# A change to a kernel

A Trainium2 kernel in raw Bass. Each change is traced through the code before it is run; then its result is given, and at the end why.

## The inputs

From the reference program:

~~~python
D_MODEL = 1024
BATCH = 1
SEQ = 256
DEPTH = 4
CHUNK = 64
N_MIXERS = 3
EPS = 1e-6
POOL_WINDOWS = (2, 4, 8, 16)
N_POOL_GROUPS = len(POOL_WINDOWS)
POOL_GROUP = D_MODEL // N_POOL_GROUPS
SB_HEAD_DIM = 64
SB_HEADS = D_MODEL // SB_HEAD_DIM
Q_BLOCK = 128
S5_GROUP = 16
S5_GROUPS = D_MODEL // S5_GROUP
S5_STATE = 64
S5_DT_MIN = 1e-3
S5_DT_MAX = 1e-1
MEM_LEN = 256
XA_HEADS = 4
XA_HEAD_DIM = D_MODEL // XA_HEADS
D_FF = ((8 * D_MODEL // 3 + 127) // 128) * 128
CONV_WIDTH = 3
N_POOL_LAYERS = (DEPTH + 2) // 3
N_SB_LAYERS = (DEPTH + 1) // 3
N_S5_LAYERS = DEPTH // 3
DEPTH_2 = 2
HEAD_DIM = 64
N_HEADS_MOBA = 6
N_HEADS_MLA = 4
N_HEADS_FOX = 6
MOBA_BLOCK = 256
MOBA_TOPK = 3
MOBA_Q_BLOCK = 32
MLA_Q_RANK = 256
MLA_KV_RANK = 128
MLA_NOPE_DIM = 64
MLA_ROPE_DIM = 32
MLA_V_DIM = 64
MLA_QK_DIM = MLA_NOPE_DIM + MLA_ROPE_DIM
ROPE_THETA = 10000.0
T5_BUCKETS = 32
T5_MAX_DIST = 1024
D_FF_2 = 2816
NORM_EPS = 1e-6
NEG_INF = -1e30
W_MOBA = N_HEADS_MOBA * HEAD_DIM
def setup_inputs(seed=0):
    out = dict(first_inputs(seed))
    for name, value in second_inputs(seed + 1).items():
        if name != "x":
            out[name + "_2"] = value
    return out
def setup_inputs(seed=0):
    import zlib
    import numpy as np
    out = dict(_drawn_inputs(seed))
    spreads = {}
    factors = {'s5_a_re': 64.0,
     's5_a_im': 2.756,
     's5_log_dt': 2.783,
     's5_b_re': 13.924,
     's5_b_im': 12.478,
     's5_c_re': 11.343,
     's5_c_im': 13.002,
     'xa_norm_g': 8.0,
     'mem_norm_g': 6.261,
     'conv_b_2': 4.804}
    for name, (base, spread) in spreads.items():
        noise = np.random.default_rng([zlib.crc32(name.encode()), seed]).standard_normal(out[name].shape)
        drawn = base * np.exp(spread * noise) if base else spread * noise
        out[name] = __import__('jax').numpy.asarray(drawn.astype(out[name].dtype))
    for name, factor in factors.items():
        out[name] = (out[name] * factor).astype(out[name].dtype)
    return out
~~~

## The kernel

This version passes the check below. Parts that the changes do not touch are left out, as marked.

~~~python
import math
from contextlib import ExitStack
import numpy as np
import concourse.bass as bass
from concourse import mybir
ALU = mybir.AluOpType
ACT = mybir.ActivationFunctionType
F32 = mybir.dt.float32
F32R = mybir.dt.float32r
I32 = mybir.dt.int32
BF16 = mybir.dt.bfloat16
AX = mybir.AxisListType.X
P = 128
T = 256
D = 1024
KT = D // P
F = 2816
FT = F // P
UW = 2048
RING = 3
EPS = 1e-6
NEG = -1e30
MAGIC = 12582912.0
# ... lines 24 to 30 stand in the diff
MIXERS = ("pool", "stick", "s5", "pool")
MIXER_UNITS = {"pool": 1, "stick": 16, "s5": 8, "hybrid": 17}
# ... lines 33 to 53 left out
        self.unit = 0
        self.part = 0
        self.evac = 0
        self.bank = [0] * RING
        self.xpair = 0
        self.sq = 0
        self.added = 0
# ... lines 61 to 75 left out
class Group:
    def __init__(self, kind, first, n, par, o0, heads=None, bias=None, decay=None):
        self.kind, self.first, self.n, self.par, self.o0 = kind, first, n, par, o0
# ... lines 79 to 84 stand in the diff
    return g.kind == "xa" or i % 2 == 1
# ... lines 86 to 95 left out
def program(pool, stick, s5, cross, ffn, hybrid):
    out = []
    for l, kind in enumerate(MIXERS):
        out += [(f"{kind}{l}", {"pool": pool, "stick": stick, "s5": s5}[kind]), (f"cross{l}", cross), (f"ffn{l}", ffn)]
# ... lines 100 to 108 stand in the diff
    with ctx:
        def sb(name, shape, dt=F32):
            return ctx.enter_context(nc.sbuf_tensor(name, shape, dt))
        def sem(name):
            return ctx.enter_context(nc.semaphore(name))
        raw = [sb(f"raw{i}", [P, UW]) for i in range(RING)]
        whi = [sb(f"whi{i}", [P, UW], F32R) for i in range(RING)]
        wlo = [sb(f"wlo{i}", [P, UW], F32R) for i in range(RING)]
        xhi, xlo = sb("xhi", [P, KT, T], F32R), sb("xlo", [P, KT, T], F32R)
        ohi, olo = sb("ohi", [P, KT, T], F32R), sb("olo", [P, KT, T], F32R)
        mhi, mlo = sb("mhi", [P, KT, T], F32R), sb("mlo", [P, KT, T], F32R)
        hhi, hlo = sb("hhi", [P, 4, T], F32R), sb("hlo", [P, 4, T], F32R)
        res = sb("res", [P, KT, T])
        sq = sb("sq", [P, KT, T])
        hn = sb("hn", [P, KT, T])
# ... lines 124 to 129 left out
        rbm = sb("rbm", [P, T])
        rbq = sb("rbq", [P, 2, T])
        rt = sb("rt", [P, 4])
        rtm = sb("rtm", [P, 4])
# ... lines 134 to 137 left out
        gtmp = sb("gtmp", [P, 2, 32 * 8])
# ... lines 139 to 145 left out
        stat = ctx.enter_context(nc.psum_tensor("stat", [P, 2, T], F32))
        sbank = [abank[0], abank[1]]
        tbank, obank = abank[2], abank[3]
        def flat(ap):
            return ap.rearrange("p a b -> p (a b)")
# ... lines 151 to 159 left out
        cq, ck, ks = (p_sb[i].rearrange("p (a t) -> p a t", a=2) for i in range(3))
# ... lines 161 to 190 left out
        def pc(name, i=0):
            return par[:, PV[name] + i:PV[name] + i + 1]
# ... lines 193 to 198 left out
        w_lo_p = sem("w_lo_p")
        unit_done = sem("unit_done")
        part_done = sem("part_done")
        evac = sem("evac")
        x_hi, x_lo = sem("x_hi"), sem("x_lo")
        m_hi, m_lo = sem("m_hi"), sem("m_lo")
        squared = sem("squared")
        added = sem("added")
# ... lines 207 to 231 left out
        moba_ps = sem("moba_ps")
        moba_sb = sem("moba_sb")
# ... lines 234 to 236 left out
        table = sem("table")
# ... lines 238 to 256 left out
        moba_tab, moba_dist = scr[0:33, 3072:3840], scr[0:33, 3840:4224]
        moba_rows = [flat(hn)[:, 3 * P * i:3 * P * i + 3 * P] for i in range(5)] + [scr[:, 4224:4608]]
# ... lines 259 to 277 left out
        def _(pe):
# ... lines 279 to 305 left out
            def project(src, by_token=False, fresh=None, per=2, between=None, nslots=2):
                u, s = m.unit, m.unit % RING
                xh, xl = {"x": (xhi, xlo), "o": (ohi, olo), "m": (mhi, mlo)}[src]
                start_unit(u, free(s))
                for kt in range(KT):
                    if fresh is not None and kt % per == 0:
                        pe.wait_ge(fresh[0], fresh[1] + kt // per + 1)
                    mm = tiles(s, kt, xh, xl, by_token, kt == 0, kt == KT - 1)
                    if kt == KT - 1:
                        mm.then_inc(unit_done, 1)
                    if between and (kt + 1) % (KT // nslots) == 0:
                        between((kt + 1) // (KT // nslots) - 1)
                m.took()
            def project_out(g):
                u0 = m.unit
                for j in range(3):
                    s = (u0 + j) % RING
                    start_unit(u0 + j, free(s))
                    if j == 0:
                        pe.wait_ge(o_lo, m.o)
                    for kt in range(6):
                        tiles(s, kt, ohi, olo, False, kt == 0, False)
                        if kt % 3 == 2:
                            attend(g, 2 * j + kt // 3, 5)
                pe.wait_ge(o_lo, m.o)
                for j in range(3):
                    s = (u0 + j) % RING
                    for kt in (6, 7):
                        mm = tiles(s, kt, ohi, olo, False, False, kt == 7)
                    mm.then_inc(unit_done, 1)
                    m.took()
                project("o")
# ... lines 338 to 344 left out
            def norm_sums():
                m.sq += 4
                m.added += 1
                pe.wait_ge(added, m.added)
                if m.norm:
                    pe.wait_ge(rb_ok, m.norm)
                sums([range(1)])
            def norm_spread(n=1):
                m.norm += 1
                pe.wait_ge(diag_ok, m.norm)
                for c in range(n):
                    for tt in range(2):
                        mm = pe.matmul(stat[:, c, tt * P:tt * P + P], ones[:], diag[:, 2 * c + tt, :],
                                       start=True, stop=True)
                mm.then_inc(spread, 1)
# ... lines 360 to 408 left out
            def value(g, i):
                a = g.first + i
                kind, hd = g.heads[i]
# ... lines 412 to 429 left out
            def attend(g, slot, last):
                between_heads(g, slot, last, score, None, turn, value)
# ... lines 432 to 449 stand in the diff
                for hd in range(4):
                    g = Group("xa", m.head, 1, hd % 2, 2 * hd)
# ... lines 452 to 472 stand in the diff
                        for kt in range(2):
                            c = kt * D + mt * P
# ... lines 475 to 477 left out
            def ffn():
# ... lines 479 to 501 left out
                for b, mm in down((u0 + FFN_UNITS - 1) % RING, 0):
# ... lines 503 to 511 stand in the diff
                    pe.wait_ge(o_lo, m.o + g + 1)
                    for i in range(2):
                        for kt in range(2):
                            c = (2 * g + kt) * 256 + i * P
                            mm = three(abank[g][:, i, :], s, slice(c, c + P), ohi[:, 2 * g + kt, :],
                                       olo[:, 2 * g + kt, :], kt == 0 and i == 0, kt == 1)
                    mm.then_inc(unit_done if g == 3 else part_done, 1)
                m.o += 4
                m.unit += 1
                m.evac += 4
            def stick():
                pend = None
                for gi in range(4):
                    g = Group("stick", m.head, 4, gi % 2, 2 * gi)
                    for n in range(3):
                        project("x", n == 2, fresh=(x_lo, m.xpair) if gi == 0 and n == 0 else None,
                                between=(lambda c, n=n: attend(pend, 2 * n + c, 5)))
# ... lines 529 to 533 left out
                    pend = g
# ... lines 535 to 574 left out
            def hybrid(l):
# ... lines 576 to 581 left out
                for n in range(3):
                    project("x", n == 2)
                    if n == 0:
                        m.sq += 1
                        pe.wait_ge(squared, m.sq)
# ... lines 587 to 624 left out
            norm_sums()
            norm_spread()
# ... lines 627 to 633 stand in the diff
                    m.evac += 4
        @block.scalar
        def _(act):
            m = Marks()
            own = [0]
            def settle(ins):
                own[0] += 1
                ins.then_inc(own_a, 1)
                act.wait_ge(own_a, own[0])
            def hi(u):
                for v in m.splits(u, n_units):
                    act.wait_ge(raw_in[v % RING], 16 * (v // RING + 1))
                    if v >= RING:
                        act.wait_ge(unit_done, v - (RING - 1))
                    act.activation(whi[v % RING][:], raw[v % RING][:], ACT.Copy).then_inc(w_hi, 1)
            def hi_loop(t, u):
                act.wait_ge(raw_in[u % RING], t * 32 + 16 * (u // RING + 1))
                act.wait_ge(unit_done, t * 6 + (u - (RING - 1)))
                act.activation(whi[u % RING][:], raw[u % RING][:], ACT.Copy).then_inc(w_hi, 1)
            def squares(src, j):
                act.activation(sq[:, 2 * j:2 * j + 2, :], src[:, 2 * j:2 * j + 2, :], ACT.Square)\
                   .then_inc(squared, 1)
# ... lines 656 to 669 left out
            def memory(l):
                act.wait_ge(mem_in, 16 * (l + 1))
                for k in range(KT):
                    ins = act.activation(mhi[:, k, :], hn[:, k, :], ACT.Identity, scale=pc(f"mem{l}", k), bias=0.0)
                ins.then_inc(m_hi, 1)
            def score(g, i):
                a = g.first + i
                kind, _ = g.heads[i]
# ... lines 678 to 682 left out
                for qt in range(2):
                    if kind == "xa":
                        src, dst, sc = flat(sbank[a % 2])[:, qt * T:qt * T + T], pr[:, qt * T:qt * T + T], 1 / 16
                    else:
                        src = dst = pr[:, 0:P] if qt == 0 else pr[:, P:3 * P]
# ... lines 688 to 691 left out
            def turn(g, i):
# ... lines 693 to 697 left out
                act.activation(pt_sb[a % 2][:, 0:w], flat(tbank)[:, 0:w], ACT.Copy,
                               scale=0.5 if g.kind == "stick" else 1.0).then_inc(pt_ok, 1)
            def value(g, i):
# ... lines 701 to 704 left out
                if g.kind == "xa":
                    act.activation(ohi[:, k:k + 2, :], obank[:], ACT.Copy).then_inc(o_hi, 1)
                else:
                    act.activation(ohi[:, k, :], obank[:, 0, :], ACT.Copy).then_inc(o_hi, 1)
            def attend(g, slot, last):
                between_heads(g, slot, last, score, None, turn, value)
                if g is not None and slot == last:
                    m.o += g.outputs
            def project_out(g, after):
                u0 = m.unit
                hi(u0 + 2)
                for slot in range(6):
                    attend(g, slot, 5)
                hi(u0 + 3)
                after(0)
                after(1)
                hi(u0 + 4)
                after(2)
                hi(u0 + 5)
                after(3)
                m.unit += 4
                m.evac += 4
            def advance(n=1):
                for _ in range(n):
                    hi(m.unit + 2)
                    m.unit += 1
# ... lines 731 to 741 stand in the diff
                    act.activation(s5p(6), s5p(4), ACT.Exp).then_inc(s5_a, 1)
# ... lines 743 to 752 stand in the diff
                    act.dma_start(scratch[5], moba_rows[5]).then_inc(moba_out, 16)
            def cross(l):
                pend = None
# ... lines 756 to 764 stand in the diff
                        m.evac += 1
                    if hd == 0:
# ... lines 767 to 772 stand in the diff
                act.activation(t_sb[j % 2], c_sb[j % 2][:, 1, :], fn).then_inc(gated, 1)
            def gated_hi(j, t=0):
                act.wait_ge(prod, t * 4 + (m.tile + j + 1))
                act.activation(hhi[:, j % 4, :], hf_sb[j % 2], ACT.Copy).then_inc(h_hi, 1)
            def ffn(st, last=None, gain=None, gelu=False):
                u0 = m.unit
                fn = ACT.Gelu_apprx_tanh if gelu else ACT.Silu
# ... lines 780 to 785 stand in the diff
                    act.dma_start(pinv, invcnt).then_inc(extra_in, 16)
                hi(u0 + 2)
                hi(u0 + 3)
                norm()
                gate(0, fn)
                hi(u0 + 4)
# ... lines 792 to 797 stand in the diff
# ... lines 798 to 817 left out
            def pool(l):
# ... lines 819 to 834 stand in the diff
                    g = Group("stick", m.head, 4, gi % 2, 2 * gi)
# ... lines 836 to 844 left out
                    pend = g
                project_out(pend, lambda j: pair(j, "xa1"))
            def s5_layer():
# ... lines 848 to 852 left out
                def gelu(ft):
# ... lines 854 to 856 left out
                    act.activation(ohi[:, ft, :], g_sb[ft % 2], ACT.Copy).then_inc(o_hi, 1)
# ... lines 858 to 935 left out
            act.dma_start(hn[:], mem_t).then_inc(mem_in, 16)
            act.dma_start(res[:], x_t).then_inc(x_in, 16)
            for dst, src in ((par[:], pv), (pinv, invcnt)):
                act.dma_start(dst, src).then_inc(consts_in, 16)
# ... lines 940 to 947 left out
            hi(0)
            for st, (name, fn) in enumerate(program(pool, stick, s5_layer, cross, ffn, hybrid)):
# ... lines 950 to 957 stand in the diff
# ... lines 958 to 976 left out
        def _(pool_):
# ... lines 978 to 980 left out
            def settle(ins):
                own[0] += 1
                ins.then_inc(own_g, 1)
                pool_.wait_ge(own_g, own[0])
# ... lines 985 to 996 stand in the diff
# ... lines 997 to 1013 left out
# ... lines 1014 to 1035 stand in the diff
                        lo_loop(t, u0 + 5 + i)
                if ends_stream:
                    for i in range(4):
                        lo_loop(TURNS - 1, u0 + 5 + i)
                m.split = u0 + FFN_UNITS + 2
                m.unit = u0 + FFN_UNITS
            def table_part(n):
                hf, c = n // 2, n % 2
                js = slice(2 * hf, 2 * hf + 2)
# ... lines 1045 to 1053 left out
                pool_.tensor_tensor(t, t, u, ALU.subtract if c == 0 else ALU.add).then_inc(table, 1)
            def s5_layer():
# ... lines 1056 to 1083 left out
                units(8)
            pool_.memset(zero[:], 0.0).then_inc(zeroed, 1)
# ... lines 1086 to 1104 stand in the diff
                elif kind == "stick":
                    pool_.wait_ge(moba_out, 32)
                    units(16, table_part)
# ... lines 1108 to 1119 stand in the diff
            own = [0]
# ... lines 1121 to 1123 left out
            def settle(ins=None):
                if ins is not None:
                    step(ins)
                dve.wait_ge(own_v, own[0])
            def tt(out_, a, b, op):
                return dve.tensor_tensor(out_, a, b, op)
            def stt(out_, a, s, b, op0, op1):
                return dve.scalar_tensor_tensor(out_, a, s, b, op0, op1)
            def twice(ap):
                return ap.unsqueeze(1).to_broadcast([P, 2, T])
# ... lines 1134 to 1144 stand in the diff
                n = sum(c for c, _ in means)
# ... lines 1146 to 1156 left out
                for _ in range(3):
                    settle(stt(z, y, -0.5, y, ALU.mult, ALU.mult))
                    settle(tt(z, z, x, ALU.mult))
                    settle(stt(y, z, 1.5, y, ALU.add, ALU.mult))
# ... lines 1161 to 1166 stand in the diff
                    ins = stt(dst[:, k, :], res[:, k, :], pc(gain, k), rb[:], ALU.mult, ALU.mult)
# ... lines 1168 to 1170 left out
            def input_lo(j, gain):
                dve.wait_ge(x_hi, m.xpair + 1)
                m.xpair += 1
                for k in (2 * j, 2 * j + 1):
# ... lines 1175 to 1186 stand in the diff
                s, pr, c = flat(sbank[a % 2]), p_sb[a % 3], 8 * (a % 3)
# ... lines 1188 to 1195 left out
                if kind == "stick":
                    tt(pr[:, 0:3 * P], s[:, 0:3 * P], mask[:], ALU.add).then_inc(ready, 1)
# ... lines 1198 to 1227 left out
            def value(g, i):
# ... lines 1229 to 1232 left out
                if g.kind == "xa":
                    tt(olo[:, k:k + 2, :], obank[:], ohi[:, k:k + 2, :].bitcast(F32), ALU.subtract).then_inc(o_lo, 1)
                else:
                    tt(olo[:, k, :], obank[:, 0, :], ohi[:, k, :].bitcast(F32), ALU.subtract).then_inc(o_lo, 1)
            def attend(g, slot, last):
                between_heads(g, slot, last, score, soften, None, value)
                if g is not None and slot == last:
                    m.o += g.outputs
            def take(kind, par, scale=None, factor=None):
                dst = {"q": q_sb, "k": k_sb, "v": v_sb}[kind][par]
                dve.wait_ge(unit_done, m.unit + 1)
                y = ybank[m.unit % RING]
                if kind == "v":
                    r = rt if factor is None else factor
                    for i in range(2):
                        ins = dve.tensor_scalar(dst[:, i, :], y[:, i, :], r[:, i:i + 1], None, ALU.mult)
                elif scale is None:
                    ins = tt(dst, y[:], twice(rb[:] if factor is None else factor), ALU.mult)
                else:
                    ins = stt(dst, y[:], scale, twice(rb[:]), ALU.mult, ALU.mult)
                ins.then_inc(evac, 1)
                m.unit += 1
                m.evac += 1
            def project_out(g, update, gain):
                u0 = m.unit
                lo(u0 + 2)
                for slot in range(6):
                    attend(g, slot, 5)
                lo(u0 + 3)
                for j in range(3):
                    dve.wait_ge(unit_done, u0 + j + 1)
                    update(j, ybank[(u0 + j) % RING])
                for j in range(4):
                    if j == 3:
                        dve.wait_ge(unit_done, u0 + 4)
                        update(3, ybank[u0 % RING])
                    if j == 1:
                        lo(u0 + 4)
                    if j == 2:
# ... lines 1272 to 1277 stand in the diff
                tt(res[:, 2 * j:2 * j + 2, :], bank[:], res[:, 2 * j:2 * j + 2, :], ALU.add).then_inc(evac, 1)
            def copy_pair(j, bank):
                dve.tensor_copy(hn[:, 2 * j:2 * j + 2, :], bank[:]).then_inc(evac, 1)
            n5 = [0]
            def s5_step(ins):
                n5[0] += 1
                ins.then_inc(s5_v, 1)
# ... lines 1285 to 1291 stand in the diff
                    s5_step(dve.tensor_scalar(R(7), R(5), 1 / (2 * np.pi), MAGIC, ALU.mult, ALU.add))
                    s5_step(dve.tensor_scalar(R(7), R(7), -MAGIC, None, ALU.add))
# ... lines 1294 to 1300 stand in the diff
                    s5_step(tt(R(10), R(6), R(9), ALU.mult))
                    s5_step(dve.tensor_scalar(R(10), R(10), -1.0, None, ALU.add))
# ... lines 1303 to 1312 left out
                    s5_step(tt(R(15), R(10), R(1), ALU.mult))
# ... lines 1314 to 1320 stand in the diff
                pend = None
# ... lines 1322 to 1330 stand in the diff
                        if hd == 0 and n == 2:
# ... lines 1332 to 1336 left out
                    pend = g
# ... lines 1338 to 1362 left out
            def gated_lo(j, t=0):
                dve.wait_ge(h_hi, t * 4 + (m.h + j + 1))
                tt(hlo[:, j % 4, :], hf_sb[j % 2], hhi[:, j % 4, :].bitcast(F32), ALU.subtract).then_inc(h_lo, 1)
            def ffn(l):
# ... lines 1367 to 1401 left out
            def banks_out(update, gain):
                for j in range(4):
# ... lines 1404 to 1406 left out
                        dve.wait_ge(unit_done, m.unit)
# ... lines 1408 to 1420 stand in the diff
                if l:
                    dve.wait_ge(extra_in, 16)
                src, dst = sq, pb
                for n, w in enumerate(POOL_WINDOWS):
                    ks, sh = slice(2 * n, KT), w // 2
# ... lines 1426 to 1431 stand in the diff
                    settle(tt(pm[:, k, :], s[:, k, 0:T], twice(pinv[:, n, :]), ALU.mult))
                    tt(pm[:, k, :], pm[:, k, :], sq[:, k, :], ALU.subtract).then_inc(mixed, 1)
                for n in range(4):
                    k = slice(2 * n, 2 * n + 2)
# ... lines 1436 to 1442 stand in the diff
                    for i in range(2):
# ... lines 1444 to 1448 left out
            def stick():
                pend = None
# ... lines 1451 to 1453 left out
                for gi in range(4):
# ... lines 1455 to 1472 left out
                    pend = g
# ... lines 1474 to 1480 stand in the diff
                    dve.wait_ge(y_ok, 2 * ft + 2)
# ... lines 1482 to 1485 left out
                def out_lo(ft):
                    dve.wait_ge(o_hi, m.o + ft + 1)
                    tt(olo[:, ft, :], g_sb[ft % 2], ohi[:, ft, :].bitcast(F32), ALU.subtract).then_inc(o_lo, 1)
# ... lines 1489 to 1522 left out
                for n in range(8):
# ... lines 1524 to 1526 left out
                    tt(res[:, n, :], cval[n % 2], res[:, n, :], ALU.add).then_inc(evac, 1)
                    m.unit += 1
# ... lines 1529 to 1535 stand in the diff
                for j in range(4):
# ... lines 1537 to 1539 left out
                    ks = slice(2 * j, 2 * j + 2)
# ... lines 1541 to 1548 stand in the diff
                    dve.wait_ge(unit_done, m.unit + 1)
# ... lines 1550 to 1566 left out
                dve.tensor_scalar(tmp[0], ks[:, 1, :], pc(f"bf{l}"), None, ALU.add).then_inc(fg_ok, 1)
                dve.wait_ge(extra_in, EXTRA[l])
                step(tt(tmp[2], ck[:, 1, :], cos_sb, ALU.mult))
# ... lines 1570 to 1575 stand in the diff
                lo(m.unit + 2)
                take("k", 0)
# ... lines 1578 to 1604 left out
                for n, kind in enumerate("qkv"):
# ... lines 1606 to 1610 left out
                    take(kind, 0, scale=0.125 if kind == "q" else None)
                    attend(gm, 4 * n + 3, 11)
# ... lines 1613 to 1625 stand in the diff
                        banks_out(add_pair, {0: "mix1", 1: None, 2: None}[l])
                    elif l == 3:
# ... lines 1628 to 1630 left out
                        for j in range(4):
                            for k in (2 * j, 2 * j + 1):
                                ins = stt(res[:, k, :], res[:, k, :], pc("final", k), rb[:], ALU.mult, ALU.mult)
                            ins.then_inc(evac, 1)
# ... lines 1635 to 1642 stand in the diff
                        update_by_norm(f"fpost{l - 4}", "mpre1" if l == 4 else None)
# ... lines 1644 to 1651 left out
        def _(sp):
            def load(u, t=0):
                sp.wait_ge(w_lo_v, t * RING + (u - RING + 1))
                sp.wait_ge(w_lo_p, t * RING + (u - RING + 1))
                sp.dma_start(raw[u % RING][:], w_all[t * RING + u]).then_inc(raw_in[u % RING], 16)
# ... lines 1657 to 1660 left out
            for b in range(RING):
                sp.dma_start(raw[b][:], w_all[b]).then_inc(raw_in[b], 16)
# ... lines 1663 to 1665 left out
            for u in range(t0, t1):
                load(u)
                n = u - tables_at
                if 0 <= n < 32:
                    sp.wait_ge(table, n + 1)
# ... lines 1671 to 1678 left out
def _columns(w, cols):
    return w[:, cols].reshape(KT, P, 256).transpose(1, 0, 2).reshape(P, UW)
def _halves(w, j, first, second):
    return _columns(w, np.r_[first + j * P:first + (j + 1) * P, second + j * P:second + (j + 1) * P])
def _run_of(w, c0, n):
    return [_columns(w, slice(c0 + 256 * i, c0 + 256 * i + 256)) for i in range(n)]
# ... lines 1685 to 1694 left out
def _hybrid_units(w, uq, ukv, wo):
# ... lines 1696 to 1700 left out
    units = [_columns(w, r(cq, cq + 256)),
             _columns(w, np.r_[ckv:ckv + P, np.tile(kr + r(32), 4)]),
             _columns(np.concatenate([w[:, np.tile(kr + swap, 4)], gate], axis=1), slice(0, 256))]
# ... lines 1704 to 1726 left out
def lay_out(i):
    f32 = np.float32
# ... lines 1729 to 1744 stand in the diff
        units += _ffn_units(i["w_up_2"][l], i["w_down_2"][l], F, 0)
# ... lines 1746 to 1768 left out
        (np.eye(P, dtype=f32), none, none), (np.ones((P, P), f32), none, none),
# ... lines 1770 to 1814 left out
~~~

## The check

Each version is built for the chip and then run in the instruction-level simulator with its race detector on. The run must end, and the outputs must be finite and agree with the reference within bounds. A version can fail by a data race, a semaphore race, a deadlock, NaN or inf, wrong values, a read of memory that it has not written, or a refusal by the build. The simulator fills memory that was never written with NaN and refuses most reads of bytes that still belong to an earlier tile.

## Change 1, to the kernel above

~~~diff
--- before.py
+++ after.py
@@ -24,7 +24,8 @@
 TWO_PI_PARTS = (6.28125, 0.0019350051879882812, 3.019916050561733e-07)
 RSQRT_SEED = 0x5F3759DF
 POOL_WINDOWS = (2, 4, 8, 16)
-CUT = 768
+CUT, CUT_LOOP, CUT_BUSY = 768, 1024, 512
+BUSY = ("cross0", "stick1", "cross1")
 XA_UNITS = 16
 FFN_UNITS = FT + FT // 2
 TURNS = (FT - 2) // 4
@@ -79,6 +80,8 @@
         self.heads = heads or [(kind, i) for i in range(n)]
         self.bias, self.decay = bias, decay
         self.outputs = n if kind == "xa" else n // 2
+def early(l, hd, n):
+    return MIXERS[l] == "pool" and hd == 0 and n < 2
 def group_o(g, i):
     return g.o0 if g.kind == "xa" else g.o0 + i // 2
 def ends(g, i):
@@ -100,9 +103,17 @@
     for l in range(2):
         out += [(f"hybrid{l}", hybrid), (f"ffn{4 + l}", ffn)]
     return out
+def share(u):
+    names = [name for name, _ in program(*[None] * 6)]
+    n = max(i for i in range(len(names)) if units_until(i) <= u)
+    for i in (n - 1, n):
+        if i >= 0 and names[i][:3] == "ffn" and 5 <= u - units_until(i) < 5 + 6 * TURNS:
+            return CUT_LOOP
+    return CUT_BUSY if names[n] in BUSY else CUT
 def units_until(stop):
     n = {"pool": 1, "stick": 16, "s5": 8, "cross": XA_UNITS, "hybrid": 17, "ffn": FFN_UNITS}
-    return sum(n[name[:-1]] for name, _ in program(*[None] * 6)[:stop])
+    names = [name for name, _ in program(*[None] * 6)]
+    return sum(n[name[:-1]] for name in names[:stop]) + (2 if stop and names[min(stop, len(names)) - 1][:4] == "pool" else 0)
 def build_decoder(nc, w_all, x_t, mem_t, pv, consts, invcnt, rope, s5_p, s5_b, s5_c, moba_t, moba_oh, sel,
                   out, stop=99):
     ctx = ExitStack()
@@ -432,18 +443,18 @@
                 if g is not None and slot == last:
                     m.o += g.outputs
             def prepare(n):
-                if n == 4:
+                if n == 5:
                     pe.wait_ge(rb_ok, m.norm)
                     pe.wait_ge(s5_v, S5_STEPS)
                     for i, r in enumerate(S5_RESULTS):
                         mm = pe.transpose(stat[:, 0, i * 32:i * 32 + 32], s5p(r), ident[0:32, 0:32])
                     mm.then_inc(s5_t, 1)
-                if 5 <= n < 11:
-                    if n == 5:
+                if 6 <= n < 12:
+                    if n == 6:
                         pe.wait_ge(s5_v, S5_STEPS + 1)
                     else:
-                        pe.wait_ge(moba_sb, n - 5)
-                    pe.matmul(flat(stat)[:, 0:3 * P], moba_tab[:, (n - 5) * P:(n - 4) * P], moba_dist, start=True,
+                        pe.wait_ge(moba_sb, n - 6)
+                    pe.matmul(flat(stat)[:, 0:3 * P], moba_tab[:, (n - 6) * P:(n - 5) * P], moba_dist, start=True,
                               stop=True).then_inc(moba_ps, 1)
             def cross(l):
                 pend = None
@@ -452,21 +463,30 @@
                     for n, (src, tok) in enumerate((("m", False), ("m", True), ("x", False))):
                         if hd == 0 and n == 0:
                             pe.wait_ge(m_lo, l + 1)
-                        if hd == 0 and n == 2:
+                        late = MIXERS[l] == "pool"
+                        if hd == 0 and n == 2 and not late:
                             norm_sums()
-                        project(src, tok, fresh=(x_lo, m.xpair) if hd == 0 and n == 2 else None,
-                                between=(lambda c, n=n: attend(pend, 2 * n + c, 5)))
+                        def between(c):
+                            if late and c == 0 and (hd, n) == (0, 2):
+                                norm_sums()
+                            if late and c == 0 and (hd, n) == (1, 0):
+                                norm_spread()
+                            attend(pend, 2 * n + c, 5)
+                        if not early(l, hd, n):
+                            project(src, tok, fresh=(x_lo, m.xpair) if hd == 0 and n == 2 else None,
+                                    between=between)
                         if hd == 0 and n == 2:
                             m.xpair += 4
-                            norm_spread()
+                            if not late:
+                                norm_spread()
                         if l == 0:
                             prepare(3 * hd + n)
                     m.head += 1
                     pend = g
                     g.out = m.evac
+                project_out(pend)
                 if l == 0:
                     pe.wait_ge(moba_sb, 6)
-                project_out(pend)
             def down(s, p):
                 for b in range(4):
                     for mt in (2 * b, 2 * b + 1):
@@ -503,9 +523,12 @@
                     mm.then_inc(part_done if b < 3 else unit_done, 1)
                 m.unit, m.h, m.evac = u0 + FFN_UNITS, f0 + FT, e0 + FT + 4
                 m.bank = [m.evac] * RING
-            def pool():
+            def pool(l):
                 norm_sums()
                 norm_spread()
+                pe.wait_ge(m_lo, l + 1)
+                project("m")
+                project("m", True)
                 u, s = m.unit, m.unit % RING
                 start_unit(u)
                 for g in range(4):
@@ -627,7 +650,7 @@
             for st, (name, fn) in enumerate(program(pool, stick, s5_layer, cross, ffn, hybrid)):
                 if st == stop:
                     break
-                fn(int(name[-1])) if name[:-1] in ("cross", "hybrid") else fn()
+                fn(int(name[-1])) if name[:-1] in ("pool", "cross", "hybrid") else fn()
                 if name in ("ffn3", "ffn4", "ffn5"):
                     norm_sums()
                     norm_spread()
@@ -731,11 +754,12 @@
                     m.evac += 1
             def prepare(n):
                 if n == 0:
+                    act.wait_ge(m_lo, 1)
                     for dst, src in ((hn[0:32, 0:1, :].rearrange("p a t -> p (a t)"), s5_p[:, 0:256]),
                                      (hn[0:32, 1, 0:P], s5_p[:, 256:384]), (moba_tab, moba_t),
                                      (moba_dist, moba_oh)):
                         act.dma_start(dst, src).then_inc(late_in, 16)
-                if n == 1:
+                if n == 3:
                     act.wait_ge(late_in, 16 * N_LATE_DMAS)
                     act.activation(s5p(3), s5p(2), ACT.Exp).then_inc(s5_a, 1)
                     act.wait_ge(s5_v, 1)
@@ -743,10 +767,10 @@
                     act.wait_ge(s5_v, 8)
                     act.activation(s5p(8), s5p(5), ACT.Sin)
                     act.activation(s5p(9), s5p(5), ACT.Sin, scale=0.5).then_inc(s5_a, 1)
-                if 6 <= n < 12:
-                    act.wait_ge(moba_ps, n - 5)
-                    act.activation(moba_rows[n - 6], flat(stat)[:, 0:3 * P], ACT.Copy).then_inc(moba_sb, 1)
-                if n == 11:
+                if 7 <= n < 13:
+                    act.wait_ge(moba_ps, n - 6)
+                    act.activation(moba_rows[n - 7], flat(stat)[:, 0:3 * P], ACT.Copy).then_inc(moba_sb, 1)
+                if n == 12:
                     act.wait_ge(moba_sb, 6)
                     act.dma_start(scratch[0:5].rearrange("h p n -> p h n"),
                                   flat(hn)[:, 0:15 * P].rearrange("p (h n) -> p h n", h=5)).then_inc(moba_out, 16)
@@ -756,9 +780,11 @@
                 for hd in range(4):
                     g = Group("xa", m.head, 1, hd % 2, 2 * hd)
                     for n in range(3):
-                        hi(m.unit + 2)
                         if l == 0:
                             prepare(3 * hd + n)
+                        if early(l, hd, n):
+                            continue
+                        hi(m.unit + 2)
                         attend(pend, 2 * n, 5)
                         attend(pend, 2 * n + 1, 5)
                         m.unit += 1
@@ -767,6 +793,8 @@
                         norm()
                     m.head += 1
                     pend = g
+                if l == 0:
+                    prepare(12)
                 project_out(pend, lambda j: pair(j, f"ffn{l}"))
             def gate(j, fn, t=0):
                 act.wait_ge(conv, t * 12 + 3 * (m.tile + j) + 3)
@@ -780,6 +808,8 @@
                 if st == 0:
                     act.wait_ge(moba_out, 32)
                     act.dma_start(mask[:], consts[2]).then_inc(mask_in, 16)
+                if st in (1, 2):
+                    act.wait_ge(m_lo, st + 1)
                 if st < 3:
                     act.dma_start(hn[:], mem_t).then_inc(mem_in, 16)
                 if st == 2:
@@ -792,6 +822,8 @@
                 gated_hi(0)
                 gate(1, fn)
                 gated_hi(1)
+                if st < 3:
+                    memory(st + 1)
                 def turn_(t, last=False):
                     for i in range(6):
                         j = 2 + i - i // 3
@@ -819,16 +851,17 @@
                 norm()
                 if l == 0:
                     act.wait_ge(consts_in, 16 * N_CONST_DMAS)
-                memory(l)
-                hi(m.unit + 1)
+                    memory(0)
+                hi(m.unit + 2)
                 for g in range(4):
                     act.wait_ge(mixed, m.mix + 1)
                     m.mix += 1
                     act.activation(ohi[:, 2 * g:2 * g + 2, :], pm[:, 2 * g:2 * g + 2, :], ACT.Copy)\
                        .then_inc(o_hi, 1)
                 m.o += 4
-                hi(m.unit + 2)
-                m.unit += 1
+                hi(m.unit + 4)
+                m.unit += 3
+                m.evac += 2
             def stick():
                 pend = None
                 for gi in range(4):
@@ -950,8 +983,6 @@
                 if st == stop:
                     break
                 kind, l = name[:-1], int(name[-1])
-                if kind in ("stick", "s5"):
-                    memory(l)
                 if kind == "ffn":
                     ffn(l, gelu=l >= 4)
                     if l < 3:
@@ -985,12 +1016,13 @@
             def lo(u):
                 for v in m.splits(u, n_units):
                     pool_.wait_ge(w_hi, v + 1)
-                    pool_.tensor_tensor(wlo[v % RING][:, 0:CUT], raw[v % RING][:, 0:CUT],
-                                        whi[v % RING][:, 0:CUT].bitcast(F32), ALU.subtract).then_inc(w_lo_p, 1)
+                    c = slice(0, share(v))
+                    pool_.tensor_tensor(wlo[v % RING][:, c], raw[v % RING][:, c],
+                                        whi[v % RING][:, c].bitcast(F32), ALU.subtract).then_inc(w_lo_p, 1)
             def lo_loop(t, u):
                 pool_.wait_ge(w_hi, t * 6 + (u + 1))
-                pool_.tensor_tensor(wlo[u % RING][:, 0:CUT], raw[u % RING][:, 0:CUT],
-                                    whi[u % RING][:, 0:CUT].bitcast(F32), ALU.subtract).then_inc(w_lo_p, 1)
+                pool_.tensor_tensor(wlo[u % RING][:, 0:CUT_LOOP], raw[u % RING][:, 0:CUT_LOOP],
+                                    whi[u % RING][:, 0:CUT_LOOP].bitcast(F32), ALU.subtract).then_inc(w_lo_p, 1)
             def power_step():
                 n = steps[0]
                 steps[0] += 1
@@ -1014,22 +1046,23 @@
                 settle(pool_.tensor_tensor(gw[:, 4, :], gw[:, 0, :], gw[:, 1, :], ALU.mult))
                 settle(pool_.tensor_tensor(gw[:, 0, :], gw[:, 2, :], gw[:, 3, :], ALU.subtract))
                 settle(pool_.tensor_tensor(gw[:, 1, :], gw[:, 4, :], gw[:, 4, :], ALU.add))
-            def add_squares():
-                for j in range(4):
-                    pool_.wait_ge(squared, m.sq + j + 1)
-                    if j:
-                        settle(pool_.tensor_tensor(sq[:, 0:2, :], sq[:, 0:2, :], sq[:, 2 * j:2 * j + 2, :], ALU.add))
-                pool_.tensor_tensor(sq[:, 0, :], sq[:, 0, :], sq[:, 1, :], ALU.add).then_inc(added, 1)
-                m.sq += 4
+            def memory(l):
+                pool_.wait_ge(m_hi, l + 1)
+                for k in range(KT):
+                    ins = pool_.scalar_tensor_tensor(mlo[:, k, :], hn[:, k, :], pc(f"mem{l}", k),
+                                                     mhi[:, k, :].bitcast(F32), ALU.mult, ALU.subtract)
+                ins.then_inc(m_lo, 1)
             def units(n, each=None):
                 for i in range(n):
                     lo(m.unit + 2)
                     m.unit += 1
                     if each:
                         each(i)
-            def ffn():
+            def ffn(st):
                 u0 = m.unit
                 lo(u0 + 4)
+                if st < 3:
+                    memory(st + 1)
                 ends_stream = u0 + FFN_UNITS == n_units
                 with nc.gpsimd.Fori(0, TURNS - ends_stream) as t:
                     for i in range(6):
@@ -1086,19 +1119,18 @@
             for tab in (e1, e16):
                 settle(pool_.memset(tab[:, 0, :, 0:1], 1.0))
                 settle(pool_.memset(tab[:, 1, :, 0:1], 0.0))
-            add_squares()
-            add_squares()
             lo(0)
+            memory(0)
             for st, (name, fn) in enumerate(program(None, None, None, None, None, None)):
                 if st == stop:
                     break
                 kind, l = name[:-1], int(name[-1])
                 if kind == "ffn":
-                    ffn()
+                    ffn(l)
                 elif kind == "s5":
                     s5_layer()
                 elif name == "cross0":
-                    units(7)
+                    units(5)
                     pool_.wait_ge(s5_v, S5_STEPS + 1)
                     settle(pool_.tensor_copy(gw[:, 0:2, :], s5v[:, 1:3, :]))
                     units(9, lambda i: power_step() if i < 8 else None)
@@ -1108,12 +1140,7 @@
                 elif name == "cross1":
                     units(16, lambda i: table_part(16 + i))
                 else:
-                    units({"pool": 1, "stick": 16, "cross": 16, "hybrid": 17}[kind])
-                if kind == "hybrid":
-                    m.sq += 1
-                add_squares()
-                if kind == "hybrid" or name in ("ffn3", "ffn4"):
-                    add_squares()
+                    units({"pool": 3, "cross": 14 if l < 4 and MIXERS[l] == "pool" else 16, "hybrid": 17}[kind])
         @block.vector
         def _(dve):
             m = Marks()
@@ -1134,11 +1161,12 @@
             def lo(u):
                 for v in m.splits(u, n_units):
                     dve.wait_ge(w_hi, v + 1)
-                    tt(wlo[v % RING][:, CUT:], raw[v % RING][:, CUT:], whi[v % RING][:, CUT:].bitcast(F32),
+                    c = slice(share(v), UW)
+                    tt(wlo[v % RING][:, c], raw[v % RING][:, c], whi[v % RING][:, c].bitcast(F32),
                        ALU.subtract).then_inc(w_lo_v, 1)
             def lo_loop(t, u):
                 dve.wait_ge(w_hi, t * 6 + (u + 1))
-                tt(wlo[u % RING][:, CUT:], raw[u % RING][:, CUT:], whi[u % RING][:, CUT:].bitcast(F32),
+                tt(wlo[u % RING][:, CUT_LOOP:], raw[u % RING][:, CUT_LOOP:], whi[u % RING][:, CUT_LOOP:].bitcast(F32),
                    ALU.subtract).then_inc(w_lo_v, 1)
             def norm(dst=None, means=((2, D),)):
                 r = rt if dst is None else dst
@@ -1161,6 +1189,13 @@
                 for c in range(n):
                     ins = dve.tensor_scalar(diag[:, c, :], ident[:], r[:, c:c + 1], None, ALU.mult)
                 ins.then_inc(diag_ok, 1)
+            def add_squares(j):
+                dve.wait_ge(squared, m.sq + 1)
+                m.sq += 1
+                if j:
+                    settle(tt(sq[:, 0:2, :], sq[:, 0:2, :], sq[:, 2 * j:2 * j + 2, :], ALU.add))
+                if j == 3:
+                    tt(sq[:, 0, :], sq[:, 0, :], sq[:, 1, :], ALU.add).then_inc(added, 1)
             def normed(dst, gain, each=None):
                 dve.wait_ge(rb_ok, m.norm)
                 for k in range(KT):
@@ -1175,12 +1210,6 @@
                     ins = stt(xlo[:, k, :], res[:, k, :], pc(gain, k), xhi[:, k, :].bitcast(F32),
                               ALU.mult, ALU.subtract)
                 ins.then_inc(x_lo, 1)
-            def memory(l):
-                dve.wait_ge(m_hi, l + 1)
-                for k in range(KT):
-                    ins = stt(mlo[:, k, :], hn[:, k, :], pc(f"mem{l}", k), mhi[:, k, :].bitcast(F32),
-                              ALU.mult, ALU.subtract)
-                ins.then_inc(m_lo, 1)
             def score(g, i):
                 a = g.first + i
                 kind, _ = g.heads[i]
@@ -1272,6 +1301,9 @@
                         lo(u0 + 5)
                     if gain:
                         input_lo(j, gain)
+                    if j:
+                        add_squares(j - 1)
+                add_squares(3)
                 m.unit += 4
                 m.evac += 4
             def add_pair(j, bank):
@@ -1285,7 +1317,7 @@
                 dve.wait_ge(s5_v, n5[0])
             def prepare(n):
                 R = s5p
-                if n == 1:
+                if n == 3:
                     dve.wait_ge(s5_a, 1)
                     s5_step(tt(R(4), R(0), R(3), ALU.mult))
                     s5_step(tt(R(5), R(1), R(3), ALU.mult))
@@ -1294,7 +1326,7 @@
                     for part in TWO_PI_PARTS:
                         s5_step(stt(R(5), R(7), -part, R(5), ALU.mult, ALU.add))
                     s5_step(dve.tensor_scalar(R(5), R(5), 3.1415925, -3.1415925, ALU.min, ALU.max))
-                if n == 2:
+                if n == 4:
                     dve.wait_ge(s5_a, 3)
                     s5_step(tt(R(9), R(9), R(9), ALU.mult))
                     s5_step(dve.tensor_scalar(R(9), R(9), -2.0, 1.0, ALU.mult, ALU.add))
@@ -1314,7 +1346,7 @@
                     s5_step(tt(R(14), R(14), R(15), ALU.subtract))
                     s5_step(tt(R(14), R(14), R(12), ALU.mult))
                     assert n5[0] == S5_STEPS, n5
-                if n == 5:
+                if n == 6:
                     dve.wait_ge(s5_t, 1)
                     s5_step(dve.tensor_copy(s5v[:].rearrange("p a b -> p (a b)"), stat[:, 0, 0:160]))
             def cross(l):
@@ -1322,9 +1354,11 @@
                 for hd in range(4):
                     g = Group("xa", m.head, 1, hd % 2, 2 * hd)
                     for n, kind in enumerate("kvq"):
-                        lo(m.unit + 2)
                         if l == 0:
                             prepare(3 * hd + n)
+                        if early(l, hd, n):
+                            continue
+                        lo(m.unit + 2)
                         attend(pend, 2 * n, 5)
                         if n == 0 and g.first >= 2:
                             dve.wait_ge(valued, g.first - 1)
@@ -1408,13 +1442,16 @@
                     update(j, abank[j])
                     if gain and j:
                         input_lo(j - 1, gain)
+                    if j:
+                        add_squares(j - 1)
                 if gain:
                     input_lo(3, gain)
+                add_squares(3)
                 m.part += 3
                 m.evac += 4
             def pool(l):
                 norm()
-                lo(m.unit)
+                lo(m.unit + 1)
                 if l == 0:
                     dve.wait_ge(consts_in, 16 * N_CONST_DMAS)
                 settle(normed(sq, f"mix{l}"))
@@ -1426,6 +1463,7 @@
                     step(tt(dst[:, ks, sh:T], src[:, ks, sh:T], src[:, ks, 0:T - sh], ALU.add))
                     settle(dve.tensor_copy(dst[:, ks, 0:sh], src[:, ks, 0:sh]))
                     src, dst = dst, (pa if n % 2 == 0 else pb)
+                lo(m.unit + 2)
                 for n in range(4):
                     k = slice(2 * n, 2 * n + 2)
                     s = pb if n % 2 == 0 else pa
@@ -1436,7 +1474,8 @@
                     dve.wait_ge(o_hi, m.o + n + 1)
                     tt(olo[:, k, :], pm[:, k, :], ohi[:, k, :].bitcast(F32), ALU.subtract).then_inc(o_lo, 1)
                 m.o += 4
-                memory(l)
+                take("k", 0, factor=rbm[:])
+                take("v", 0, factor=rtm)
                 lo(m.unit + 2)
                 m.unit += 1
                 def scaled(j, bank):
@@ -1474,7 +1513,6 @@
                 project_out(pend, add_pair, "xa1")
             def s5_layer():
                 norm()
-                memory(2)
                 dve.wait_ge(m_lo, 3)
                 normed(hn, "mix2").then_inc(hn_ok, 1)
                 def out_tile(ft):
@@ -1529,7 +1567,9 @@
                     m.evac += 1
                     if n % 2 == 0 and n:
                         input_lo(n // 2 - 1, "xa2")
+                        add_squares(n // 2 - 1)
                 input_lo(3, "xa2")
+                add_squares(3)
             def update_by_norm(gain, next_gain=None):
                 norm()
                 dve.wait_ge(rb_ok, m.norm)
@@ -1541,8 +1581,10 @@
                     tt(res[:, ks, :], res[:, ks, :], hn[:, ks, :], ALU.add).then_inc(evac, 1)
                     if next_gain and j:
                         input_lo(j - 1, next_gain)
+                        add_squares(j - 1)
                 if next_gain:
                     input_lo(3, next_gain)
+                    add_squares(3)
                 m.evac += 4
             def hybrid(l):
                 def latent(dst):
@@ -1570,6 +1612,7 @@
                 settle(tt(tmp[3], ks[:, 0, :], sin_sb, ALU.mult))
                 tt(mla_kr, tmp[2], tmp[3], ALU.add)
                 lo(m.unit + 2)
+                m.sq += 1
                 norm(rtm, ((2, 256), (2, 128)))
                 dve.wait_ge(unit_done, m.unit + 1)
                 take("q", 0, scale=0.125)
@@ -1613,13 +1656,15 @@
                 project_out(gc, copy_pair, None)
                 update_by_norm(f"mpost{l}", f"fpre{l}")
             dve.wait_ge(square_in, 32)
+            for j in range(4):
+                add_squares(j)
             norm(rtm)
+            for j in range(4):
+                add_squares(j)
             for st, (name, fn) in enumerate(program(pool, stick, s5_layer, cross, ffn, hybrid)):
                 if st == stop:
                     break
                 kind, l = name[:-1], int(name[-1])
-                if kind == "stick":
-                    memory(l)
                 if kind == "ffn":
                     ffn(l)
                     if l < 3:
@@ -1635,8 +1680,10 @@
                             if j:
                                 dve.wait_ge(evac, m.evac + j)
                                 input_lo(j - 1, "mpre0")
+                                add_squares(j - 1)
                         dve.wait_ge(evac, m.evac + 4)
                         input_lo(3, "mpre0")
+                        add_squares(3)
                         m.evac += 4
                     else:
                         banks_out(copy_pair, None)
@@ -1729,16 +1776,19 @@
     units, params = [], []
     for l, kind in enumerate(MIXERS):
         j = l // 3
+        cross = []
+        for h in range(4):
+            c = slice(256 * h, 256 * h + 256)
+            cross += [_columns(i["xa_wkv"][l], c), _columns(i["xa_wkv"][l][:, D:], c), _columns(i["xa_wq"][l], c)]
         if kind == "pool":
+            units += cross[0:2]
+            cross = cross[2:]
             units.append(i["pool_w"][j].reshape(4, 2, P, 256).transpose(2, 0, 1, 3).reshape(P, UW))
         elif kind == "stick":
             units += _thirds(i["sb_w_qkv"][j], 4) + _run_of(i["sb_w_o"][j], 0, 4)
         else:
             units += [_halves(i["s5_w_glu"][j], n, 0, D) for n in range(KT)]
-        for h in range(4):
-            c = slice(256 * h, 256 * h + 256)
-            units += [_columns(i["xa_wkv"][l], c), _columns(i["xa_wkv"][l][:, D:], c), _columns(i["xa_wq"][l], c)]
-        units += _run_of(i["xa_wo"][l], 0, 4)
+        units += cross + _run_of(i["xa_wo"][l], 0, 4)
         units += _ffn_units(i["ffn_w_up"][l], i["ffn_w_down"][l], 0, F)
     for l in range(2):
         units += _hybrid_units(i["w_in_2"][l], i["w_uq_2"][l], i["w_ukv_2"][l], i["w_o_2"][l])
~~~

### Trace

1. Hunks in order.
- Constants: `CUT` becomes three cuts, plus `BUSY`.
- `early` is true for the first K and V of a cross layer after a pool mixer.
- `share(u)` picks a column cut. `units_until` adds 2 after a pool layer.
- PE `prepare` shifts by one index. PE cross skips early units, moves the norm inside `between`, and moves the `moba_sb` wait after `project_out`.
- PE pool projects two memory units first.
- Act: `prepare` shifts, with an `m_lo` wait and a `prepare(12)`. `memory(st+1)` runs inside ffn. Pool now counts 3 units and 2 extra `evac`.
- GpSimd: cuts by `share`, loses `add_squares`, gains `memory`; unit counts change.
- DVE: gains `add_squares(j)` on `squared`, `added`, `sq`; loses `memory`; takes K and V in pool.
- `lay_out`: K and V weights of head 0 go before `pool_w`.

2. Stream order. The layout gives K0, V0, pool_w, Q0. PE runs `project("m")`, `project("m", True)`, the pool unit, then Q at (0,2). These agree. `units_until(1)` = 1+2 = 3, and `units_until(2)` = 17 = 3+14. `units_until(3)` = 50, the same as before. GpSimd's cross0 is 5+9 = 14. Counts agree.

3. Do both halves of `wlo` meet at one column? Both `lo` functions call `share(v)`, and both loop forms use `CUT_LOOP`. TURNS = 5, so loop units are u0+5 to u0+34. FFN_UNITS = 33 puts the last two in the next layer, hence the test of `n - 1`. A unit split by `lo` on one engine and `lo_loop` on the other would still get 1024 on both. No gap or overlap can form.

4. Pool layer 0, first trips. Act issues `hi(0)`, then norm, `memory(0)`, `hi(2)`. GpSimd does `lo(0)` and `memory(0)` on `m_hi` 1, then lo(2), lo(3), lo(4). DVE does `lo(1)` on `w_hi` 2, which `hi(2)` supplies without waiting on `mixed`. It then does `lo(2)`, and after the olo writes it takes K (`unit_done` 1) and V (2). Those takes leave `m.unit` at 2, so the next `lo(m.unit + 2)` is lo(4), needing `w_hi` 5. Act's `hi(m.unit + 4)` is hi(4): unit 3 waits `unit_done` 1 and unit 4 waits 2. Neither needs the pool unit. Every engine leaves with unit 3, and no cycle exists here.

5. Evacuations: DVE adds 2 in takes and 4 in `banks_out`; PE's two `m.took()` plus 4 give 6; Act adds `m.evac += 2` ahead of the pairs. In cross, Act's `continue` skips both `m.unit` and `m.evac`. The counts stay aligned.

6. The take reads `rbm` and `rtm`. The memory norm is the first norm; by pool time DVE has passed `normed`, which waits `rb_ok` at `m.norm`, later than the memory spread. For layer 3, `k_sb[0]` and `v_sb[0]` were last read by cross2's PE work, before later `unit_done` increments that DVE has waited for. That closes the write-after-read.

7. Who protects `hn`, now that GpSimd reads it? In cross0, `prepare(0)` waits `m_lo` 1 before its DMAs. In ffn1 and ffn2, Act waits `m_lo` 2 and 3 before the load. In ffn0, `moba_out` 32 follows the moba rows, themselves after `m_lo` 1. The S5 layer retains `dve.wait_ge(m_lo, 3)` before `normed(hn, "mix2")`. Each overwrite has its wait.

8. `mhi` and `mlo` are rewritten in ffn(st). Act's `memory(st + 1)` comes after gate(1), which waits `conv`, downstream of PE's ffn matmuls and thus of cross(st)'s reads. GpSimd waits `m_hi`. `par` is ordered through `consts_in` and then `m_hi`. The scalar_tensor_tensor on GpSimd uses SBUF only and one [P,1] scalar, so the PSUM ban is untouched; the Trainium skill does not state a ban on that form there.

9. Removed GpSimd `add_squares`. DVE waits `squared` at m.sq+1, settles each sum, and increments `added` at j == 3. In `project_out`, j = 1, 2, 3 add 0, 1, 2, then 3. Act's pair(j) needs only updates already made: three precede the loop, and update 3 precedes add 2. `hi(u0+4)` and `hi(u0+5)` need `unit_done` u0+2 and u0+3. The S5 layer calls at n = 2, 4, 6 and the end. Each full set is four calls.

10. Number of sets: two at start; one per ordinary layer; hybrid two, with `m.sq += 1` for its middle square; ffn3 two; ffn4 two; ffn5 one, since `next_gain` is None. The removed GpSimd code had the same counts. `sq` chunks are rewritten by Act only after PE's sums, which now depend on DVE's `added`; the initial Act wait is among left-out lines.

11. Late norm. PE at (0,2), c == 0, waits `added`. DVE's `banks_out` reaches it using only the finished pool parts. The sums go to `stat`, away from the open ybank group, so the zero region rule for PSUM is not involved. DVE then norms. PE continues to (1,0), unit 4, whose weights come from hi(4) and lo(4), and its bank from V's take. `norm_spread` at its midpoint releases Act's norm and then Q's take. Act had done hi(5) first, on `unit_done` 3. No circle.

12. Prepare chain. At index 3 DVE and Act exchange `s5_a` and `s5_v`. PE transposes at 5 after `rb_ok`; DVE copies at 6; PE moba at 6 waits `S5_STEPS + 1`. Act at 7 waits `moba_ps` 1; PE at 7 waits `moba_sb` 1. The last PE is index 11 with slice 5; Act's `prepare(12)` waits `moba_ps` 6. Act's copy at n waits only PE's n-1, whose attends Act has served. PE's `moba_sb` 6 wait after `project_out` still precedes the next `stat` write.

13. GpSimd in cross0: `units(5)` ends with lo(9). That needs hi(9), issued at index 6 on `unit_done` 7, PE's index 5. Then it waits for DVE's index 6 copy, which needs `s5_t` from PE index 5. PE's index 6 unit is 7, already split. The wait is satisfiable.

14. Weighing: no fault was found in the printed lines. The riskiest new access is GpSimd's read of `hn` in `memory`, closed by `act.wait_ge(m_lo, 1)` and `act.wait_ge(m_lo, st + 1)`. Residual doubt lies in aliases and initial square waits left out. The forecast is a pass.

Verdict before the run: it passes the check (chance of passing: 77 in 100).

### Result

The version was refused by the build.

~~~text
ValueError: I-12912: Engine Pool is invalid for TensorScalarPtr instruction. Must be DVE. A scalar_tensor_tensor runs only on the Vector engine (DVE), and the compiler refuses the program. Use nc.vector.scalar_tensor_tensor
  line 1862, in kernel: build_decoder(nc, out=out, **args)
  line 1007, in build_decoder: @block.gpsimd
  line 1123, in _: memory(0)
  line 1052, in memory: ins = pool_.scalar_tensor_tensor(mlo[:, k, :], hn[:, k, :], pc(f"mem{l}", k),
~~~

## Trying a fix

The build refuses a TensorScalarPtr instruction on Pool. Line 1862 calls `build_decoder`, line 1007 opens `@block.gpsimd`, line 1123 calls `memory(0)`, and line 1052 issues `pool_.scalar_tensor_tensor`, a form for DVE alone. The change set it off by moving `memory` from DVE to Pool with its operation unchanged. `memory(st + 1)` issues the same form; no other printed Pool line does. To leave the work on Pool, the repair must form `hn` times gain minus `mhi` with operations that Pool takes. Two `tensor_tensor` passes do so and leave the work on Pool. The product needs F32 storage, since writing it to F32R `mlo` could lose the low part. `hn` serves: Act has finished with it at `m_hi`, and its next loads follow `m_lo`. A settle must separate the passes.

~~~diff
--- before.py
+++ after.py
@@ -1050,6 +1050,9 @@
                 pool_.wait_ge(m_hi, l + 1)
                 for k in range(KT):
-                    ins = pool_.scalar_tensor_tensor(mlo[:, k, :], hn[:, k, :], pc(f"mem{l}", k),
-                                                     mhi[:, k, :].bitcast(F32), ALU.mult, ALU.subtract)
+                    ins = pool_.tensor_tensor(hn[:, k, :], hn[:, k, :], pc(f"mem{l}", k).to_broadcast([P, T]),
+                                              ALU.mult)
+                settle(ins)
+                for k in range(KT):
+                    ins = pool_.tensor_tensor(mlo[:, k, :], hn[:, k, :], mhi[:, k, :].bitcast(F32), ALU.subtract)
                 ins.then_inc(m_lo, 1)
             def units(n, each=None):
~~~

Both passes are `tensor_tensor`, which Pool already issues, so the refused form is gone. The settle orders products before subtractions, and `m_lo` still rises once per layer. New risks are the broadcast gain, a left-out reader of the unscaled `hn`, and Pool's added `own_g` counts. Each memory load refreshes `hn`, and the settles lie before the Fori loop. The build stopped early, so a race or deadlock from the large reordering may still show. A pass is moderately likely. Chance of passing: 68 in 100.

The patched version passed the check.

The run confirms that the build accepts both `tensor_tensor` passes on GpSimd, the broadcast gain included, and that the check finds no race, deadlock or wrong value; the patched version was not run on a chip. The patch cures the fault. It gives up the fused operation, one `settle` now parts the passes, and `hn` no longer keeps the unscaled memory. No printed line needs the same mending.

## Why change 1 failed

The refusal is for the pairing of engine and operation, and the rule comes from the build's message: `scalar_tensor_tensor` belongs to the Vector engine. Shapes, memories and order play no part. Before the change the same arithmetic stood in the DVE block as `stt(mlo[:, k, :], hn[:, k, :], ...)`, where `stt` is `dve.scalar_tensor_tensor`, which is legal there.

On a chip. The build refuses this version, so no program exists and nothing reaches a chip.

The trace in hindsight. Step 8 went wrong. It reached the exact instruction and wrote that it "uses SBUF only and one [P,1] scalar" and that "the Trainium skill does not state a ban on that form there". Not having found a ban was taken as permission. Operand memory was checked; whether GpSimd accepts the operation was not.

The printed code gave a warning. Every printed use of the fused form before the change sits on DVE, through `stt`. The GpSimd compute lines printed from before the change use only `tensor_tensor`, `tensor_copy` and `memset`. The removed `def memory(l)` was a DVE helper, so this hunk introduced a new pairing of engine and operation, which deserved to be the main risk.

Step 14 instead ranked the read of `hn` as the riskiest new access and left the operation out of its residual doubt. The recounts in steps 2, 3, 4, 11 and 13 hold.

To carry over. When a change moves a helper from the Vector engine to GpSimd, check each operation for legality on the new engine as well as its operands; `scalar_tensor_tensor` is accepted on DVE only.
